# A change to a kernel

A Trainium2 kernel in Tile. Each change is traced through the code before it is run; then its result is given, and at the end why.

## The inputs

From the reference program:

~~~python
D_MODEL = 1024
BATCH = 1
SEQ = 256
DEPTH = 1
MEM_LEN = 256
DA_HEADS = 8
DA_DK = D_MODEL // (2 * DA_HEADS)
DA_DV = 2 * DA_DK
Q_BLOCK = 128
RET_HEADS = 4
RET_DV = D_MODEL // RET_HEADS
RET_DK = RET_DV // 2
RET_CHUNK = 128
MEM_HEADS = 4
MEM_DH = D_MODEL // MEM_HEADS
N_BRANCH = 3
BRANCH_W = D_MODEL
N_GROUPS = 4
EXPERTS_PER_GROUP = 4
N_EXPERTS = N_GROUPS * EXPERTS_PER_GROUP
EXPERT_TOPK = 2
D_FF_EXPERT = D_MODEL // 2
DEEPNORM_ALPHA = (2.0 * DEPTH) ** 0.25
DEEPNORM_BETA = (8.0 * DEPTH) ** -0.25
EPS = 1e-5
SPLIT_SIZES = (DA_HEADS * 2 * DA_DK, DA_HEADS * 2 * DA_DK, DA_HEADS * DA_DV,
               RET_HEADS * RET_DK, RET_HEADS * RET_DK, RET_HEADS * RET_DV, RET_HEADS * RET_DV,
               MEM_HEADS * MEM_DH, N_BRANCH * D_MODEL)
SPLIT_POINTS = tuple(int(v) for v in np.cumsum(SPLIT_SIZES)[:-1])
IN_WIDTH = int(sum(SPLIT_SIZES))
VALUE_SLOTS = (2, 5)
kernel_name = 'hybrid_diffattn_retention_memxattn_hmoe_deepnorm'
~~~

The reference program's inputs, by name, type and shape:

~~~text
x: float32 [1, 256, 1024]
mem: float32 [1, 256, 1024]
w_in: float32 [1, 1024, 10240]
b_gate: float32 [1, 3072]
w_mem_kv: float32 [1, 1024, 2048]
da_lambda: float32 [1, 4, 64]
da_norm_g: float32 [1, 128]
ret_gn_g: float32 [1, 1024]
ret_gn_b: float32 [1, 1024]
w_branch: float32 [1, 3, 1024, 1024]
w_o: float32 [1, 1024, 1024]
ln1_g: float32 [1, 1024]
ln1_b: float32 [1, 1024]
w_rg: float32 [1, 1024, 4]
b_rg: float32 [1, 4]
w_re: float32 [1, 1024, 16]
b_re: float32 [1, 16]
w1: float32 [1, 16, 1024, 512]
w3: float32 [1, 16, 1024, 512]
w2: float32 [1, 16, 512, 1024]
ln2_g: float32 [1, 1024]
ln2_b: float32 [1, 1024]
~~~

## The kernel

This version passes the check below. Parts that the changes do not touch are left out, as marked.

~~~python
import math
from contextlib import ExitStack
import concourse.bass as bass
import concourse.tile as tile
from concourse import mybir
from concourse._compat import with_exitstack
from concourse.masks import make_identity
F32 = mybir.dt.float32
F32R = mybir.dt.float32r
BF16 = mybir.dt.bfloat16
I32 = mybir.dt.int32
AF = mybir.ActivationFunctionType
OP = mybir.AluOpType
AX = mybir.AxisListType
PSUM = bass.MemoryType.PSUM
T, D = 256, 1024
KC = D // 128
NT = T // 128
ALPHA = 2.0 ** 0.25
EPS = 1e-5
LAM0 = 0.2
DA_H, RET_H, MEM_H = 8, 4, 4
NE = 16
FF = 512
SLOTS = 64
BIG = 1e30
RAW_BUFS = 7
HL_BUFS = 4
AHEAD = (5,) * 16
RW = (3, 4, 5)
G0 = (4, 6, 5, 7)
LO = 1
GATHER = (10, 13, 17, 21, 25, 28, 32, 34)
BACK = (37, 40, 45, 50)
BACK0 = (48, 50, 52, 56)
PROD = 8
WARM = (8, 8, 28)
FALLBACK = True
class Weights:
    def __init__(self, nc, pools, halves, plain=(), pieces={}):
        self.nc = nc
        self.raw_p, self.hl_p, self.region = pools
        self.halves = halves
        self.plain = set(plain)
        self.pieces = pieces
        self.n = 2 * len(halves)
        self.raw, self.hl, self.where = {}, {}, {}
        self.loaded = 0
        self.ready = 0
        self.copied = 0
        self.reach = self.n
        self.done = 0
        self.lent = set()
    def load(self, where=None, parts=1):
        if self.loaded == len(self.halves) or (where is not None and where not in self.lent):
            return
        i = self.loaded
        parts = self.pieces.get(i, parts)
        if where is None:
            t = self.raw_p.tile([128, 4, 512], F32, name="raw")
        else:
            t = self.region(where, [128, 4, 512], name="lraw")
        for v, src in self.halves[i]:
            d = v(t)
            n = src.shape[1]
            s = max(1, n // parts)
            for k in range(0, n, s):
                self.nc.sync.dma_start(d[:, k:k + s], src[:, k:k + s])
        self.raw[i], self.where[i] = t, where
        self.loaded += 1
    def lend(self, where):
        self.lent.add(where)
        self.load(where)
    def take_back(self, where):
        self.lent.discard(where)
    def free(self, i):
        del self.raw[i]
        self.load(self.where[i])
    def view(self, j):
        return self.raw[j // 2][:, 2 * (j % 2):2 * (j % 2) + 2, :]
    def copy(self, limit):
        while self.copied < min(self.n, self.done + self.reach) and len(self.hl) < limit and self.copied // 2 in self.raw:
            j = self.copied
            self.copied += 1
            if j // 2 in self.plain:
                continue
            hi = self.hl_p.tile([128, 2, 512], F32R, name="hi")
            lo = self.hl_p.tile([128, 2, 512], F32R, name="lo")
            self.nc.scalar.copy(hi, self.view(j))
            self.hl[j] = (hi, lo)
    def rest(self, count, eng=None):
        while self.ready < self.copied and count > 0:
            j = self.ready
            self.ready += 1
            if j // 2 in self.plain:
                continue
            count -= 1
            hi, lo = self.hl[j]
            (eng or self.nc.vector).tensor_sub(lo, self.view(j), hi)
            if j % 2 == 1:
                self.free(j // 2)
    def fill(self, limit):
        self.rest(self.n)
        while True:
            c = self.copied
            self.copy(min(limit, len(self.hl) + 1))
            self.rest(self.n)
            if self.copied == c:
                return
    def parts(self, j):
        return (self.view(j),) if j // 2 in self.plain else self.hl[j]
    def used(self, j):
        self.done = j + 1
        if j // 2 in self.plain:
            if j % 2 == 1:
                self.free(j // 2)
        else:
            del self.hl[j]
def half_views(w):
    v = w.rearrange("(k p) n -> p k n", p=128)
    n = v.shape[1]
    return [[(lambda t: t, v[:, i:i + 4, :])] for i in range(0, n, 4)]
def down_halves(w2):
    v = w2.rearrange("(k p) n -> p k n", p=128)
    return [[(lambda t: t.rearrange("p (k m) n -> p k (m n)", m=2), v[:, i:i + 2, :])] for i in range(0, 4, 2)]
# ... lines 126 to 145 left out
):
    nc = tc.nc
    ctx.enter_context(tc.manual_schedule())
    consts = ctx.enter_context(tc.tile_pool(name="consts", bufs=1))
    reg = ctx.enter_context(tc.tile_pool(name="reg", bufs=1))
    raw_p = ctx.enter_context(tc.tile_pool(name="rawp", bufs=RAW_BUFS))
    hl_p = ctx.enter_context(tc.tile_pool(name="hlp", bufs=HL_BUFS))
    work = ctx.enter_context(tc.tile_pool(name="work", bufs=2))
    tags = {"mp": ("wA", 3), "daz": ("wA", 3), "sig": ("wB", 3), "mpT": ("wB", 3), "daT": ("wC", 2), "dao": ("wC", 2),
            "daa": ("wD", 2)}
    def temp(shape, name, dt=F32):
        tag, bufs = tags[name]
        return work.tile(shape, dt, name=name, tag=tag, bufs=bufs)
    small = ctx.enter_context(tc.tile_pool(name="small", bufs=2))
    psum = ctx.enter_context(tc.tile_pool(name="psum", bufs=4, space=PSUM))
    def region(i, shape, dt=F32, name="r"):
        return reg.tile(shape, dt, name=f"{name}_{i}", tag=f"R{i}")
    def bank(tag, shape, bufs=4):
        t = psum.tile([128, 512], F32, name=tag, tag=tag, bufs=bufs)
        if shape is None:
            return t
        a, b = shape
        return t.rearrange("p (a b) -> p a b", a=a)
# ... lines 169 to 172 left out
    def block(w, c0):
        return half_views(w[:, c0:c0 + 512])
    def add(kind, g, src, c0):
        names.append((kind, g))
        halves.extend(block(src, c0))
# ... lines 178 to 199 left out
    halves += [wo_l[0], wo_r[0], wo_l[1], wo_r[1]]
    ups = [block(w1[0, e], 0) + block(w3[0, e], 0) for e in range(NE)]
    downs = [down_halves(w2[0, e]) for e in range(NE)]
    plain = []
    halves += ups[0]
    for e in range(NE):
        if e + 1 < NE:
            halves += ups[e + 1]
        plain += [len(halves) + h for h in range(2)]
        halves += downs[e]
    W = Weights(nc, (raw_p, hl_p, region), halves, plain, {len(halves) - 1: 2})
    cols_t = consts.tile([128, 24 + 8 + 8 + 1 + 16], F32, name="cols_t")
    mraw = raw_p.tile([128, KC, T], F32, name="raw")
    mv_ = memT.rearrange("(k p) t -> p k t", p=128)
    nc.sync.dma_start(mraw[:, 0:2], mv_[:, 0:2])
    W.load(parts=2)
    for k in range(2, KC, 2):
        nc.sync.dma_start(mraw[:, k:k + 2], mv_[:, k:k + 2])
    W.load(parts=2)
    xraw = raw_p.tile([128, KC, T], F32, name="raw")
    nc.sync.dma_start(xraw, xT.rearrange("(k p) t -> p k t", p=128))
    for _ in range(RAW_BUFS - 4):
        W.load()
    nc.scalar.dma_start(cols_t, cols)
    lam_t = temp([128, 4, 64], "daz")
    nc.scalar.dma_start(lam_t, bass.AP(tensor=da_lambda.tensor, offset=da_lambda.offset, ap=[[0, 128], [1, 256]]))
    br_t = consts.tile([128, 20], F32, name="br_t")
    nc.scalar.dma_start(br_t, bass.AP(tensor=b_r.tensor, offset=b_r.offset, ap=[[0, 128], [1, 20]]))
    def split_to(hi, lo, src, step):
        n = src.shape[1]
        for k in range(0, n, step):
            nc.scalar.copy(hi[:, k:k + step], src[:, k:k + step])
            nc.vector.tensor_sub(lo[:, k:k + step], src[:, k:k + step], hi[:, k:k + step])
    junk = consts.tile([128, 128], F32, name="junk")
    nc.gpsimd.memset(junk, 1.0)
    nc.scalar.activation(junk[:, 0:1], junk[:, 0:1], AF.Exp)
    mh = region(2, [128, KC, T], F32R, "mh")
    ml = region(3, [128, KC, T], F32R, "ml")
    split_to(mh[:, 0:2], ml[:, 0:2], mraw[:, 0:2], 2)
    W.fill(1)
    split_to(mh[:, 2:4], ml[:, 2:4], mraw[:, 2:4], 2)
    W.fill(2)
    split_to(mh[:, 4:8], ml[:, 4:8], mraw[:, 4:8], 2)
    W.fill(4)
    xh = region(0, [128, KC, T], F32R, "xh")
    xl = region(1, [128, KC, T], F32R, "xl")
    split_to(xh, xl, xraw, 2)
    del mraw, xraw
    W.load()
    W.load()
    W.fill(HL_BUFS)
    ident = consts.tile([128, 128], F32, name="ident")
    make_identity(nc, ident)
    fold = consts.tile([128, SLOTS], F32, name="fold")
    nc.vector.tensor_add(fold, ident[:, 0:SLOTS], ident[:, SLOTS:128])
    ident_r = consts.tile([128, 128], F32R, name="ident_r")
    nc.vector.tensor_copy(ident_r, ident)
    dist = reg.tile([128, 384], F32, name="dist", tag="dist")
    nc.gpsimd.iota(dist[:, 0:256], pattern=[[-1, 256]], base=128, channel_multiplier=1, allow_small_or_imprecise_dtypes=True)
    nc.gpsimd.affine_select(out=dist[:, 0:256], in_=dist[:, 0:256], pattern=[[-1, 256]], compare_op=OP.is_ge,
                            fill=BIG, base=128, channel_multiplier=1)
    nc.gpsimd.tensor_copy(dist[:, 256:384], dist[:, 128:256])
    rel = temp([128, 256], "daa")
    nc.gpsimd.iota(rel, pattern=[[1, 256]], base=0, channel_multiplier=-1, allow_small_or_imprecise_dtypes=True)
    nc.gpsimd.affine_select(out=rel, in_=rel, pattern=[[1, 256]], compare_op=OP.is_ge, fill=1e5, base=0,
                            channel_multiplier=-1)
    decay = reg.tile([128, RET_H, 256], F32, name="decay", tag="sel")
    for h in range(RET_H):
        nc.scalar.activation(decay[:, h, :], rel, AF.Exp, scale=math.log(1.0 - 2.0 ** (-5.0 - h)))
    before = consts.tile([128, 128], BF16, name="before")
    nc.gpsimd.memset(before, 1.0)
    nc.gpsimd.affine_select(out=before, in_=before, pattern=[[1, 128]], compare_op=OP.is_gt, fill=0.0, base=0,
                            channel_multiplier=-1)
    ones = consts.tile([128, 128], BF16, name="ones")
    nc.gpsimd.memset(ones, 1.0)
    lower = consts.tile([128, 4, 4], F32, name="lower")
    nc.gpsimd.memset(lower, 1.0)
    nc.gpsimd.affine_select(out=lower, in_=lower, pattern=[[1, 4], [-1, 4]], compare_op=OP.is_gt, fill=0.0, base=0,
                            channel_multiplier=0)
    mhalf = consts.tile([128, 2], F32, name="mhalf")
    nc.gpsimd.memset(mhalf, -0.5)
    slot1 = consts.tile([128, SLOTS], F32, name="slot1")
    nc.gpsimd.iota(slot1, pattern=[[1, SLOTS]], base=1, channel_multiplier=0, allow_small_or_imprecise_dtypes=True)
    lprod = temp([128, 2, 64], "daT")
    nc.vector.tensor_mul(lprod, lam_t[:, 0:4:2, :], lam_t[:, 1:4:2, :])
    lsum = small.tile([128, 2], F32, name="lsum", bufs=1)
    nc.vector.reduce_sum(lsum, lprod, axis=AX.X)
    lexp = small.tile([128, 2], F32, name="lexp", bufs=1)
    nc.scalar.activation(lexp, lsum, AF.Exp)
    neglam = consts.tile([128, 1], F32, name="neglam")
    nc.vector.tensor_sub(neglam, lexp[:, 1:2], lexp[:, 0:1])
    nc.vector.tensor_scalar(neglam, neglam, -LAM0, None, op0=OP.add)
    mm = {}
    def stationary(j, first, hi, lo, ah, al, k0):
        if first:
            mm[j // 4] = [bank("mm", (2, 256)) for _ in range(2)]
        for kk in range(2):
            k = k0 + kk
            for c in range(4):
                p = mm[j // 4][c // 2][:, c % 2, :]
                cs = slice(c * 128, c * 128 + 128)
                for i, (w, a) in enumerate(((hi, ah), (hi, al), (lo, ah))):
                    nc.tensor.matmul(p, w[:, kk, cs], a[:, k, :], start=(k == 0 and i == 0 and c % 2 == 0),
                                     stop=(k == KC - 1 and i == 2), skip_group_check=True)
    def moving(j, first, hi, lo, ah, al, k0):
        if first:
            mm[j // 4] = [bank("mm", None) for _ in range(2)]
        for kk in range(2):
            k = k0 + kk
            for t in range(NT):
                p = mm[j // 4][t]
                ts = slice(t * 128, t * 128 + 128)
                for i, (w, a) in enumerate(((hi, ah), (lo, ah), (hi, al))):
                    nc.tensor.matmul(p, a[:, k, ts], w[:, kk, :], start=(k == 0 and i == 0),
                                     stop=(k == KC - 1 and i == 2))
    R = {}
    R["mk"] = region(4, [128, KC, T], name="mk")
    R["mq"] = region(6, [128, KC, T], name="mq")
    R["mv"] = region(5, [128, NT, D], name="mv")
    def copy_out(dst, src, scale, eng):
        if eng == 0:
            nc.scalar.activation(dst, src, AF.Copy, scale=scale)
        elif scale == 1.0:
            nc.vector.tensor_copy(dst, src)
        else:
            nc.vector.tensor_scalar(dst, src, scale, None, op0=OP.mult)
    def evac_T(key, g, banks, scale):
        for i, p in enumerate(banks):
            c = 4 * g + 2 * i
            copy_out(R[key][:, c:c + 2, :], p, scale, i)
    def evac_rows(key, g, banks):
        for t, p in enumerate(banks):
            copy_out(R[key][:, t, 512 * g:512 * g + 512], p, 1.0, t)
    def evac(kind, g, banks):
# ... lines 334 to 358 left out
        elif kind[0] == "b":
            n = int(kind[1])
            for i, p in enumerate(banks):
                c = slice(4 * g + 2 * i, 4 * g + 2 * i + 2)
                if n == 2:
                    nc.vector.tensor_mul(R["merged"][:, c, :], R["gate"][:, c, :], p)
                else:
                    s = temp([128, 2, 256], "sig")
                    nc.vector.tensor_mul(s, R["gate"][:, c, :], p)
                    nc.vector.tensor_add(R["merged"][:, c, :], R["merged"][:, c, :], s)
                if n == 1:
                    nc.scalar.copy(R["oh"][:, c, :], R["merged"][:, c, :])
                    nc.vector.tensor_sub(R["ol"][:, c, :], R["merged"][:, c, :], R["oh"][:, c, :])
    side = {}
    def at(slot, f, *a):
        side.setdefault(slot, []).append((f, a))
    def rsqrt_eps(dst, src, scale=1.0):
        nc.vector.tensor_scalar(dst, src, scale, EPS, op0=OP.mult, op1=OP.add)
        nc.gpsimd.tensor_tensor(dst, dst, mhalf[:, 0:dst.shape[1]], op=OP.pow)
    M = {}
    def mem_scores(h, t):
        if t == 0:
            M[h, "s"] = bank("sd", (2, 256))
        for i in range(2):
            nc.tensor.matmul(M[h, "s"][:, t, :], R["mq"][:, 2 * h + i, t * 128:t * 128 + 128],
                             R["mk"][:, 2 * h + i, :], start=(i == 0), stop=(i == 1))
    def mem_max(h):
        s = M[h, "s"]
        st = M[h, "st"] = small.tile([128, 4, 2], F32, name="mst")
        nc.vector.reduce_max(st[:, 0, :], s, axis=AX.X)
        nc.vector.tensor_scalar(st[:, 1, :], st[:, 0, :], -1.0, None, op0=OP.mult)
    def mem_exp(h):
        s, st = M.pop((h, "s")), M[h, "st"]
        p = M[h, "p"] = temp([128, 2, 256], "mp")
        for t in range(NT):
            nc.scalar.activation(p[:, t, :], s[:, t, :], AF.Exp, bias=st[:, 1, t:t + 1], accum_out=st[:, 2, t:t + 1])
    def mem_norm(h):
        p, st = M[h, "p"], M.pop((h, "st"))
        nc.vector.reciprocal(st[:, 3, :], st[:, 2, :])
        for t in range(NT):
            nc.vector.tensor_scalar(p[:, t, :], p[:, t, :], st[:, 3, t:t + 1], None, op0=OP.mult)
    def mem_transpose(h):
        p = M.pop((h, "p"))
        b = bank("sd", (2, 256))
        for m in range(2):
            for t in range(NT):
                nc.tensor.transpose(b[:, m, t * 128:t * 128 + 128], p[:, t, m * 128:m * 128 + 128], ident)
        pT = temp([128, 2, 256], "mpT")
        nc.scalar.copy(pT, b)
        M[h, "pT"] = pT
    def mem_av(h, e):
        if e == 0:
            M[h, "y"] = bank("sd", (2, 256))
        for m in range(2):
            c = 256 * h + 128 * e
            nc.tensor.matmul(M[h, "y"][:, e, :], R["mv"][:, m, c:c + 128], M[h, "pT"][:, m, :],
                             start=(m == 0), stop=(m == 1))
        if e == 1:
            y = M.pop((h, "y"))
            if h == 0:
                R["ym"] = region(7, [128, KC, T], name="ym")
            nc.vector.tensor_copy(R["ym"][:, 2 * h:2 * h + 2, :], y)
    A = {}
    slopes = [2.0 ** (-8.0 * (h + 1.0) / DA_H) for h in range(DA_H)]
    def da_scores(h):
        s = [bank("sd", None) for _ in range(2)]
        for c in range(2):
            ps = slice(64 * c, 64 * c + 64)
            nc.tensor.matmul(s[c][:, 0:256], R["dq"][ps, h, 128:256], R["dk"][ps, h, :], start=True, stop=True)
        for c in range(2):
            ps = slice(64 * c, 64 * c + 64)
            nc.tensor.matmul(s[c][:, 256:384], R["dq"][ps, h, 0:128], R["dk"][ps, h, 0:128], start=True, stop=True)
        z = temp([128, 2, 384], "daz")
        for c in range(2):
            nc.vector.scalar_tensor_tensor(z[:, c, :], dist, -slopes[h], s[c][:, 0:384], op0=OP.mult, op1=OP.add)
        A[h, "z"] = z
    def da_max(h):
        z = A[h, "z"]
        st = A[h, "st"] = small.tile([128, 4, 4], F32, name="dst")
        nc.vector.reduce_max(st[:, 0, 0:2], z[:, :, 0:256], axis=AX.X)
        nc.vector.reduce_max(st[:, 0, 2:4], z[:, :, 256:384], axis=AX.X)
        nc.vector.tensor_scalar(st[:, 1, :], st[:, 0, :], -1.0, None, op0=OP.mult)
    def da_exp(h):
        z, st = A[h, "z"], A[h, "st"]
        for i in range(4):
            ks = slice(0, 256) if i < 2 else slice(256, 384)
            nc.scalar.activation(z[:, i % 2, ks], z[:, i % 2, ks], AF.Exp, bias=st[:, 1, i:i + 1],
                                 accum_out=st[:, 2, i:i + 1])
    def da_combine(h):
        z, st = A.pop((h, "z")), A.pop((h, "st"))
        nc.vector.reciprocal(st[:, 3, :], st[:, 2, :])
        nc.vector.tensor_scalar(st[:, 0, 0:4:2], st[:, 3, 1:4:2], neglam, None, op0=OP.mult)
        a = temp([128, 384], "daa")
        for t, ks in ((0, slice(0, 256)), (1, slice(256, 384))):
            nc.vector.tensor_scalar(a[:, ks], z[:, 1, ks], st[:, 0, 2 * t:2 * t + 1], None, op0=OP.mult)
            nc.vector.scalar_tensor_tensor(a[:, ks], z[:, 0, ks], st[:, 3, 2 * t:2 * t + 1], a[:, ks],
                                           op0=OP.mult, op1=OP.add)
        A[h, "a"] = a
    def da_transpose(h):
        a = A.pop((h, "a"))
        b = bank("sd", None)
        for i in range(3):
            nc.tensor.transpose(b[:, i * 128:i * 128 + 128], a[:, i * 128:i * 128 + 128], ident)
        aT = temp([128, 384], "daT")
        nc.scalar.copy(aT, b[:, 0:384])
        A[h, "aT"] = aT
    def da_av(h):
        aT = A.pop((h, "aT"))
        vs = slice(128 * h, 128 * h + 128)
        b = bank("sd", None)
        nc.tensor.matmul(b[:, 0:128], aT[:, 256:384], R["dv"][:, 0, vs], start=True, stop=True)
        for m in range(2):
            nc.tensor.matmul(b[:, 128:256], aT[:, 128 * m:128 * m + 128], R["dv"][:, m, vs], start=(m == 0),
                             stop=(m == 1))
        st = small.tile([128, 2], F32, name="dss")
        for t in range(NT):
            nc.scalar.activation(junk, b[:, 128 * t:128 * t + 128], AF.Square, accum_out=st[:, t:t + 1])
        A[h, "av"], A[h, "ss"] = b, st
    def da_rms(h):
        rs = A[h, "rs"] = small.tile([128, 2], F32, name="drs")
        rsqrt_eps(rs, A.pop((h, "ss")), 1.0 / 128)
    def da_scale(h):
        b, rs = A.pop((h, "av")), A.pop((h, "rs"))
        o = A[h, "o"] = temp([128, 2, 128], "dao")
        for t in range(NT):
            nc.vector.tensor_scalar(o[:, t, :], b[:, 128 * t:128 * t + 128], rs[:, t:t + 1], None, op0=OP.mult)
    def da_out(h):
        o = A.pop((h, "o"))
        b = bank("sd", None)
        for t in range(NT):
            nc.tensor.transpose(b[:, 128 * t:128 * t + 128], o[:, t, :], ident)
        if h == 0:
            R["yd"] = region(6, [128, KC, T], name="yd")
        nc.vector.tensor_scalar(R["yd"][:, h, :], b[:, 0:256], cols_t[:, 40:41], 1.0 - LAM0, op0=OP.mult, op1=OP.mult)
    G = {}
    def ret_scores(h):
        b = bank("sd", None)
        nc.tensor.matmul(b[:, 0:256], R["rk"][:, h, 0:128], R["rq"][:, h, :], start=True, stop=True)
        nc.tensor.matmul(b[:, 256:384], R["rk"][:, h, 128:256], R["rq"][:, h, 128:256], start=True, stop=True)
        s = temp([128, 384], "daa")
        nc.vector.tensor_mul(s[:, 0:256], b[:, 0:256], decay[:, h, :])
        nc.vector.tensor_mul(s[:, 256:384], b[:, 256:384], decay[:, h, 0:128])
        G[h, "s"] = s
    def ret_av(h):
# ... lines 503 to 508 left out
        mv = G[h, "mv"] = small.tile([128, 2, 2], F32, name="bnm")
        rs = G[h, "rs"] = small.tile([128, 2], F32, name="bnr")
        for t in range(NT):
            bs = small.tile([128, 6], F32, name="bns")
# ... lines 513 to 516 left out
    def ret_norm(h):
        b, mv, rs = G.pop((h, "av")), G.pop((h, "mv")), G.pop((h, "rs"))
        o = G[h, "o"] = temp([128, 2, 256], "mp")
        for t in range(NT):
            nc.vector.tensor_scalar(o[:, t, :], b[:, t, :], mv[:, t, 0:1], rs[:, t:t + 1], op0=OP.subtract,
                                    op1=OP.mult)
    def ret_out(h):
        o = G.pop((h, "o"))
        b = bank("sd", (2, 256))
        for e in range(2):
            for t in range(NT):
                nc.tensor.transpose(b[:, e, t * 128:t * 128 + 128], o[:, t, e * 128:e * 128 + 128], ident)
        if h == 0:
            R["yr"] = region(7, [128, KC, T], name="yr")
        for e in range(2):
            c = 2 * h + e
            nc.scalar.activation(R["yr"][:, c, :], b[:, e, :], AF.Identity, scale=cols_t[:, 24 + c:25 + c],
                                 bias=cols_t[:, 32 + c:33 + c])
    def late_loads():
        R["xt"] = region(5, [128, NT, D], name="xt")
        nc.gpsimd.dma_start(R["xt"], x[0].rearrange("(t p) d -> p t d", p=128))
        R["ln1"] = region(4, [128, 2, D], name="ln1")
        nc.gpsimd.dma_start(R["ln1"], bass.AP(tensor=ln.tensor, offset=ln.offset, ap=[[0, 128], [1, 2 * D]]))
        R["wr"] = temp([128, KC, 20], "daa")
        nc.gpsimd.dma_start(R["wr"], w_r.rearrange("(k p) n -> p k n", p=128))
    wsum = consts.tile([128, 2, 20], F32, name="wsum")
    def router_scale():
        wrg = R["wrg"] = reg.tile([128, KC, 2, 20], F32, name="wrg", tag="dist")
        for n in range(2):
            c = 41 + 8 * n
            nc.vector.tensor_mul(wrg[:, :, n, :], R["wr"], cols_t[:, c:c + 8, None].to_broadcast([128, KC, 20]))
    def router_sums():
        b = bank("sd", None)
        nc.gpsimd.memset(junk, 1.0)
        for k in range(KC):
            nc.tensor.matmul(b[:, 0:40], junk, R["wrg"][:, k].rearrange("p a n -> p (a n)"), start=(k == 0),
                             stop=(k == KC - 1))
        nc.vector.tensor_copy(wsum, b[:, 0:40].rearrange("p (a n) -> p a n", a=2))
        nc.vector.tensor_add(wsum[:, 1, :], wsum[:, 1, :], br_t)
    slot = {}
    for gi, (kind, g) in enumerate(names):
        slot[kind, g] = 4 * gi
    def done(kind, g):
        return slot[kind, g] + 4
    for h in range(MEM_H):
        s = done("mv", 0) + 4 * h if h < 2 else done("mv", 1) + 4 * (h - 2)
        at(s, mem_scores, h, 0)
        at(s + 1, mem_scores, h, 1)
# ... lines 565 to 570 left out
    for h in range(DA_H):
        s = done("dv", 0) + 3 * h if h < 4 else done("dv", 1) + 3 * (h - 4)
        for d, f in enumerate((da_scores, da_max, da_exp, da_combine, da_transpose, da_av, da_rms, da_scale, da_out)):
            at(s + d, f, h)
# ... lines 575 to 578 left out
    at(slot["b0", 0], late_loads)
    at(slot["g1", 0], router_scale)
    at(slot["g1", 0] + 2, router_sums)
    def split_y(key, k):
        if k == 0:
            R["fh"] = region(8, [128, KC, T], F32R, name="fh")
            R["fl"] = region(9, [128, KC, T], F32R, name="fl")
        src = R[key]
        nc.scalar.copy(R["fh"][:, k:k + 2, :], src[:, k:k + 2, :])
        nc.vector.tensor_sub(R["fl"][:, k:k + 2, :], src[:, k:k + 2, :], R["fh"][:, k:k + 2, :])
    for key, b in (("ym", "b2"), ("yd", "b0"), ("yr", "b1")):
        for i in range(4):
            at(slot[b, 0] - 7 + i, split_y, key, 2 * i)
    def start_group(kind, g):
# ... lines 593 to 605 left out
        elif kind == "b1":
            R["oh"] = region(0, [128, KC, T], F32R, "oh")
            R["ol"] = region(1, [128, KC, T], F32R, "ol")
    nproj = 4 * len(names)
    for j in range(nproj):
        kind, g = names[j // 4]
        first = j % 4 == 0
        if first:
            start_group(kind, g)
        hi, lo = W.parts(j)
        if kind[0] == "m" and kind != "mq":
            ah, al = mh, ml
        elif kind[0] == "b":
            ah, al = R["fh"], R["fl"]
        else:
            ah, al = xh, xl
        f = moving if kind in ("mv", "dv", "rv") else stationary
        f(j, first, hi, lo, ah, al, 2 * (j % 4))
        W.used(j)
        if j % 4 == 3:
            evac(kind, g, mm.pop(j // 4))
        W.fill(HL_BUFS)
        for fn, a in side.pop(j, []):
            fn(*a)
    assert not side
    xt, ln1, wrg = R["xt"], R["ln1"], R["wrg"]
    z = [[bank("mm", None) for _ in range(2)] for _ in range(NT)]
    x1 = region(6, [128, NT, D], name="x1")
    x1h = region(8, [128, NT, D], F32R, "x1h")
    x1l = region(9, [128, NT, D], F32R, "x1l")
    preT = region(2, [128, KC, T], name="preT")
    L = small.tile([128, NT, 20], F32, name="L", bufs=1)
    def wo_mm(i, t):
        hi, lo = W.parts(nproj + i)
        hf = (i // 2) % 2
        for kk in range(2):
            k = 4 * (i // 4) + 2 * (i % 2) + kk
            ts = slice(t * 128, t * 128 + 128)
            for n, (w, a) in enumerate(((hi, R["oh"]), (lo, R["oh"]), (hi, R["ol"]))):
                nc.tensor.matmul(z[t][hf], a[:, k, ts], w[:, kk, :], start=(k == 0 and n == 0),
                                 stop=(k == KC - 1 and n == 2))
    def ln_stats(src, prep=None):
        st = small.tile([128, 2, 6], F32, name="lnst")
        mv = small.tile([128, 2], F32, name="lnmv")
        rs = small.tile([128, 1], F32, name="lnrs")
        for h in range(2):
            if prep:
                prep(h)
            nc.vector.bn_stats(st[:, h, :], src[h])
        nc.vector.bn_aggr(mv, st)
        rsqrt_eps(rs, mv[:, 1:2])
        return mv, rs
    def halves_of(a):
        return [a[:, 0:512], a[:, 512:1024]]
    def ln1_stats(t):
        v = halves_of(xt[:, t])
        return ln_stats(v, lambda h: nc.vector.scalar_tensor_tensor(v[h], v[h], ALPHA, z[t][h], op0=OP.mult, op1=OP.add))
    lb = [None, None]
    def pre_T(t, h):
        b = bank("sd", (4, 128))
        for i in range(4):
            k = 4 * h + i
            nc.tensor.transpose(b[:, i, :], xt[:, t, k * 128:k * 128 + 128], ident)
        nc.scalar.copy(preT[:, 4 * h:4 * h + 4, t * 128:t * 128 + 128], b)
    def raw_logits(t, h):
        if h == 0:
            lb[t] = bank("sd", None)
        for k in range(4 * h, 4 * h + 4):
            nc.tensor.matmul(lb[t][:, 0:20], preT[:, k, t * 128:t * 128 + 128], wrg[:, k, 0, :], start=(k == 0),
                             stop=(k == KC - 1))
    def logits(t, mv, rs):
        nrs = small.tile([128, 1], F32, name="nrs")
        nc.vector.tensor_scalar(nrs, rs, -1.0, None, op0=OP.mult)
        q = small.tile([128, 20], F32, name="lq")
        nc.vector.scalar_tensor_tensor(q, wsum[:, 0, :], mv[:, 0:1], lb[t][:, 0:20], op0=OP.mult, op1=OP.subtract)
        nc.vector.scalar_tensor_tensor(L[:, t, :], q, nrs, wsum[:, 1, :], op0=OP.mult, op1=OP.add)
    def warm(n):
        wp = bank("sd", None)
        for i in range(n):
            nc.tensor.matmul(wp[:, 0:128], ones, ones, start=True, stop=True)
    nc.scalar.activation(junk[:, 0:1], cols_t[:, 0:1], AF.Exp)
    nc.vector.tensor_scalar(junk, ident, ALPHA, None, op0=OP.mult)
    for i in range(4):
        for t in range(NT):
            wo_mm(i, t)
        W.used(nproj + i)
        W.fill(HL_BUFS)
    for r in (7, 3):
        W.lend(r)
    W.take_back(3)
    for i in range(4, 8):
        wo_mm(i, 0)
    g1, b1 = halves_of(ln1[:, 0]), halves_of(ln1[:, 1])
    s0 = ln1_stats(0)
    d, v = halves_of(x1[:, 0]), halves_of(xt[:, 0])
    for h in range(2):
        nc.vector.scalar_tensor_tensor(d[h], v[h], s0[0][:, 0:1], g1[h], op0=OP.subtract, op1=OP.mult)
    for h in range(2):
        nc.vector.scalar_tensor_tensor(d[h], d[h], s0[1], b1[h], op0=OP.mult, op1=OP.add)
    for i in range(4, 8):
        wo_mm(i, 1)
        W.used(nproj + i)
        if i == 5:
            pre_T(0, 0)
        elif i == 6:
            pre_T(0, 1)
            raw_logits(0, 0)
        if i < 6:
            W.copy(HL_BUFS)
            W.rest(1, nc.gpsimd)
    W.lend(0)
    W.lend(1)
    raw_logits(0, 1)
    def x1_parts(t, h, eng):
        hs = slice(512 * h, 512 * h + 512)
        nc.scalar.copy(x1h[:, t, hs], x1[:, t, hs])
        if eng:
            eng.tensor_sub(x1l[:, t, hs], x1[:, t, hs], x1h[:, t, hs])
    x1_parts(0, 0, None)
    x1_parts(0, 1, nc.gpsimd)
    s1 = ln1_stats(1)
    logits(0, *s0)
    nc.vector.tensor_sub(x1l[:, 0, 0:512], x1[:, 0, 0:512], x1h[:, 0, 0:512])
    acc = [None, None]
    def acc_init(t):
        acc[t] = [bank("mm", None) for _ in range(2)]
        for h in range(2):
            nc.tensor.matmul(acc[t][h], junk, x1[:, t, 512 * h:512 * h + 512], start=True, stop=True)
    pre_T(1, 0)
    warm(WARM[0])
    pre_T(1, 1)
    raw_logits(1, 0)
    raw_logits(1, 1)
    acc_init(0)
    shift1 = small.tile([128, 1], F32, name="shift")
    nc.vector.scalar_tensor_tensor(shift1, s1[0][:, 0:1], -1.0, s1[1], op0=OP.mult, op1=OP.mult)
    d, v = halves_of(x1[:, 1]), halves_of(xt[:, 1])
    W.copy(HL_BUFS)
    nc.scalar.activation(d[0], v[0], AF.Identity, scale=s1[1], bias=shift1)
    logits(1, *s1)
    nc.gpsimd.tensor_mul(d[0], d[0], g1[0])
    nc.gpsimd.tensor_add(d[0], d[0], b1[0])
    W.copy(HL_BUFS)
    x1_parts(1, 0, nc.gpsimd)
    warm(WARM[1])
    def st_tile(shape, name, dt=F32):
        return small.tile(shape, dt, name=name, bufs=1)
    Lg = L.rearrange("p t (g i) -> p (t g) i", i=4)
    vi = Lg[:, :, :, None].to_broadcast([128, 10, 4, 4])
    vj = Lg[:, :, None, :].to_broadcast([128, 10, 4, 4])
    gt = temp([128, 10, 4, 4], "daT")
    eq = temp([128, 10, 4, 4], "daa")
    nc.vector.tensor_tensor(eq, vj, vi, op=OP.is_equal)
    nc.vector.tensor_tensor(gt, vj, vi, op=OP.is_gt)
    nc.vector.tensor_mul(eq, eq, lower[:, None, :, :].to_broadcast([128, 10, 4, 4]))
    nc.vector.tensor_add(gt, gt, eq)
    rank = st_tile([128, NT, 5, 4], "rank")
    nc.vector.reduce_sum(rank.rearrange("p t g i -> p (t g) i"), gt, axis=AX.X)
    goh = st_tile([128, NT, 4], "goh")
    nc.vector.tensor_scalar(goh, rank[:, :, 0, :], 0.0, None, op0=OP.is_equal)
    Am = st_tile([128, NT, 4, 4], "Am", BF16)
    for t in range(NT):
        nc.vector.scalar_tensor_tensor(Am[:, t], rank[:, t, 1:5, :], 2.0, goh[:, t, :, None].to_broadcast([128, 4, 4]),
                                       op0=OP.is_lt, op1=OP.mult)
    Af = Am.rearrange("p t g e -> p t (g e)")
    pb = bank("sd", None)
    nc.tensor.matmul(pb[:, 0:16], before, Af[:, 0, :], start=True, stop=True)
    nc.tensor.matmul(pb[:, 16:32], ones, Af[:, 0, :], start=True, stop=False)
    nc.tensor.matmul(pb[:, 16:32], before, Af[:, 1, :], start=False, stop=True)
    nc.tensor.matmul(pb[:, 32:48], ones, Af[:, 0, :], start=True, stop=False)
    nc.tensor.matmul(pb[:, 32:48], ones, Af[:, 1, :], start=False, stop=True)
    warm(WARM[2])
    place = consts.tile([128, NT, NE], F32, name="place")
    nc.vector.scalar_tensor_tensor(place, pb[:, 0:32].rearrange("p (t e) -> p t e", t=NT), 1.0, Af, op0=OP.add,
                                   op1=OP.mult)
    counts = consts.tile([128, NE + 1], I32, name="counts")
    Cw = consts.tile([128, NT, NE, 2], F32R, name="Cw")
    cnt_f = st_tile([128, NE + 1], "cnt_f")
    nc.vector.tensor_copy(cnt_f[:, 0:NE], pb[:, 32:48])
    Q = {}
    def weights_1():
        gmax = st_tile([128, NT], "gmax")
        nc.vector.reduce_max(gmax, L[:, :, 0:4], axis=AX.X)
        o = temp([128, 2, NT, 4, 4], "dao")
        for t in range(NT):
            for n in range(2):
                nc.vector.scalar_tensor_tensor(o[:, n, t], rank[:, t, 1:5, :], float(n),
                                               goh[:, t, :, None].to_broadcast([128, 4, 4]), op0=OP.is_equal,
                                               op1=OP.mult)
        of = Q["o"] = o.rearrange("p n t g e -> p n t (g e)")
        gex = Q["gex"] = st_tile([128, NT, 4], "gex")
        nc.vector.tensor_sub(gex, L[:, :, 0:4], gmax[:, :, None].to_broadcast([128, NT, 4]))
        nc.scalar.activation(gex, gex, AF.Exp)
        ev = Q["ev"] = temp([128, 2, NT, 16], "dao")
        for n in range(2):
            nc.vector.tensor_mul(ev[:, n], of[:, n], L[:, :, 4:20])
        top = st_tile([128, 2, NT], "top")
        nc.vector.reduce_sum(top, ev, axis=AX.X)
        e2 = Q["e2"] = st_tile([128, NT], "e2")
        nc.vector.tensor_sub(e2, top[:, 1], top[:, 0])
        nc.scalar.activation(e2, e2, AF.Exp)
    def weights_2():
        nc.vector.reduce_max(cnt_f[:, NE:], cnt_f[:, 0:NE], axis=AX.X)
        gsum = st_tile([128, NT], "gsum")
        nc.vector.reduce_sum(gsum, Q["gex"], axis=AX.X)
        nc.vector.tensor_copy(counts, cnt_f)
        den = st_tile([128, NT], "den")
        nc.vector.scalar_tensor_tensor(den, Q["e2"], 1.0, gsum, op0=OP.add, op1=OP.mult)
        cc = Q["cc"] = st_tile([128, 2, NT], "cc")
        nc.vector.reciprocal(cc[:, 0], den)
        nc.vector.tensor_mul(cc[:, 1], cc[:, 0], Q["e2"])
    def weights_3():
        of, ev, cc = Q["o"], Q["ev"], Q["cc"]
        for n in range(2):
            nc.vector.tensor_mul(ev[:, n], of[:, n], cc[:, n, :, None].to_broadcast([128, NT, 16]))
        nc.vector.tensor_add(ev[:, 0], ev[:, 0], ev[:, 1])
        nc.vector.tensor_copy(Cw[:, :, :, 0], ev[:, 0])
        nc.vector.tensor_sub(Cw[:, :, :, 1], ev[:, 0], Cw[:, :, :, 0])
    B = {}
    def batch_select(key, entries):
        s = reg.tile([128, NT, 4, 2, SLOTS], F32R, name="sel", tag="sel")
        if entries[0][0] != entries[1][0]:
            e0 = entries[0][0]
            for t in range(NT):
                nc.vector.tensor_tensor(s[:, t, :, 0, :], slot1[:, None, :].to_broadcast([128, 4, SLOTS]),
                                        place[:, t, e0:e0 + 4, None].to_broadcast([128, 4, SLOTS]), op=OP.is_equal)
        else:
            for i, (e, base) in enumerate(entries):
                q = small.tile([128, NT], F32, name="plc")
                nc.vector.tensor_scalar(q, place[:, :, e], -float(base), None, op0=OP.add)
                nc.vector.tensor_tensor(s[:, :, i, 0, :], slot1[:, None, :].to_broadcast([128, NT, SLOTS]),
                                        q[:, :, None].to_broadcast([128, NT, SLOTS]), op=OP.is_equal)
        B[key, "S"] = s
    pair_regions = (2, 4, 3)
    def batch_gather(key, i):
        if (key, "xg", 0) not in B:
            for n in range(2):
                r = pair_regions[(2 * key + n) % 3]
                B[key, "xg", n] = region(r, [128, KC, 2, 2, SLOTS], F32R, "xg")
        k0, part = 2 * (i // 2), i % 2
        src = x1l if part else x1h
        s = B[key, "S"]
        b = bank("sd", (2, 256))
        for kk in range(2):
            k = k0 + kk
            for t in range(NT):
                nc.tensor.matmul(b[:, kk, :], src[:, t, k * 128:k * 128 + 128], s[:, t, :, 0, :], start=(t == 0),
                                 stop=(t == 1))
        v = b.rearrange("p k (e s) -> p k e s", e=4)
        for n in range(2):
            dst = B[key, "xg", n][:, k0:k0 + 2, :, part, :]
            if key == 0 and n == 1 and i in G0:
                nc.vector.tensor_copy(dst, v[:, :, 2 * n:2 * n + 2, :])
            else:
                nc.scalar.copy(dst, v[:, :, 2 * n:2 * n + 2, :])
    c_ring = st_tile([128, 8], "cring")
    def batch_dup(key):
        for t in range(NT):
            nc.gpsimd.tensor_copy(B[key, "S"][:, t, :, 1, :], B[key, "S"][:, t, :, 0, :])
    def batch_back(key, i, e):
        s = B[key, "S"].rearrange("p t e a s -> p t e (a s)")
        b = bank("sd", None)
        for t in range(NT):
            nc.tensor.matmul(b[:, t * 128:t * 128 + 128], s[:, t, i, :], ident_r, start=True, stop=True)
        for t in range(NT):
            nc.tensor.matmul(b[:, 256:258], s[:, t, i, :], Cw[:, t, e, :], start=(t == 0), stop=(t == 1))
        B[key, "ST", i] = E["st"][:, 4 * (key % 2) + i, :]
        nc.scalar.copy(B[key, "ST", i], b[:, 0:256])
        n = 4 * (key % 2) + i
        B[key, "c", i] = c_ring[:, n:n + 1]
        nc.vector.reduce_sum(B[key, "c", i], b[:, 256:258], axis=AX.X)
    y_ring = region(5, [128, 2, 2, 512], F32R, "y")
    E = {"ny": 0}
    def up(wq, j0, key, i, name, extra=None):
        p = bank("sd", None)
        for q in range(4):
            ws = wq.parts(j0 + q)
            for kk in range(2):
                k = 2 * q + kk
                a = B[key, "xg", i // 2][:, k, i % 2].rearrange("p a s -> p (a s)")
                for n, w in enumerate(ws):
                    nc.tensor.matmul(p, a, w[:, kk, :], start=(k == 0 and n == 0), stop=(k == KC - 1 and n == 1))
            wq.used(j0 + q)
            if q == 3:
                r = temp([128, 512], name)
                nc.scalar.copy(r, p)
            if extra:
                extra(q)
            wq.fill(HL_BUFS)
        return r
    def fold_T(p, r, n):
        for f in range(4):
            nc.tensor.matmul(p[:, f, 64 * n:64 * n + 64], r[:, f * 128:f * 128 + 128], fold, start=True, stop=True)
    def hidden(p):
        sh = temp([128, 4, SLOTS], "dao")
        hm = temp([128, 4, SLOTS], "daa")
        def product():
            nc.scalar.activation(sh, p[:, :, 0:SLOTS], AF.Silu)
            nc.vector.tensor_mul(hm, sh, p[:, :, SLOTS:128])
        return hm, product
    def down(wq, j0, hm, c, extra=None):
# ... lines 907 to 909 left out
        for k in range(4):
# ... lines 911 to 915 left out
            if k == 3:
                nc.scalar.activation(y[:, 0], p, AF.Copy, scale=c)
                nc.vector.scalar_tensor_tensor(y[:, 1], p, c, y[:, 0], op0=OP.mult, op1=OP.subtract)
            if extra:
                extra(k)
            wq.fill(HL_BUFS)
        return y
    def scatter(y, st):
        for t in range(NT):
            for n in range(2):
                for m in range(2):
                    rs = slice(64 * m, 64 * m + 64)
                    nc.tensor.matmul(acc[t][m], st[rs, t * 128:t * 128 + 128], y[rs, n, :], start=False, stop=True,
                                     skip_group_check=True)
    late = {}
    def when(e, s, f, *a):
        late.setdefault(12 * e + s, []).append((f, a))
    def pieces(e, s0):
        def f(q):
            for fn, a in late.pop(12 * e + s0 + q, []):
                fn(*a)
        return f
    for b in range(4):
        first = 4 * b - 4
        if b:
            when(first, 9, batch_select, b, [(4 * b + i, 0) for i in range(4)])
            for i, n in enumerate(GATHER):
                when(first, n, batch_gather, b, i)
            when(first, 30, batch_dup, b)
        for i in range(4):
            when(first, (BACK if b else BACK0)[i], batch_back, b, i, 4 * b + i)
    batch_select(0, [(i, 0) for i in range(4)])
    nc.vector.scalar_tensor_tensor(d[1], v[1], s1[0][:, 0:1], g1[1], op0=OP.subtract, op1=OP.mult)
    nc.vector.scalar_tensor_tensor(d[1], d[1], s1[1], b1[1], op0=OP.mult, op1=OP.add)
    x1_parts(1, 1, nc.vector)
    for i in (0, 2, 1, 3):
        batch_gather(0, i)
    W.rest(LO)
    for i in (4, 6, 5, 7):
        batch_gather(0, i)
    batch_dup(0)
    W.fill(HL_BUFS)
    for s, f in zip(RW, (weights_1, weights_2, weights_3)):
        when(-1, s, f)
    j = nproj + 8
    def last_init():
        acc_init(1)
        E["st"] = region(6, [128, 8, T], F32R, "st")
    def up_both(wq, j0, key, i, early, extra=(None, None)):
        r = up(wq, j0, key, i, "mp", extra[0])
        p = bank("sd", (4, 128))
        for f, a in early:
            f(*a)
        fold_T(p, r, 0)
        r = up(wq, j0 + 4, key, i, "mpT", extra[1])
        fold_T(p, r, 1)
        return p
    hid, product = hidden(up_both(W, j, 0, 0, [(last_init, ())], (pieces(-1, 0), pieces(-1, 4))))
    j += 8
    product()
    prev = None
    for e in range(NE):
        W.reach = AHEAD[e]
        nxt = None
        if e + 1 < NE:
            n = (e + 1) // 4, (e + 1) % 4
            pT = up_both(W, j, *n, [(scatter, prev)] if prev else [], (pieces(e, 0), pieces(e, 4)))
            j += 8
            nxt, product = hidden(pT)
            when(e, PROD, product)
        if e == 13:
            ln2 = region(2, [128, 2, D], name="ln2")
            nc.gpsimd.dma_start(ln2, bass.AP(tensor=ln.tensor, offset=ln.offset + 2 * D, ap=[[0, 128], [1, 2 * D]]))
        y = down(W, j, hid, B[e // 4, "c", e % 4], pieces(e, 8))
        j += 4
        if e + 1 == NE:
            scatter(*prev)
        prev = (y, B[e // 4, "ST", e % 4])
        hid = nxt
    scatter(*prev)
    assert j == W.n and not late
    if FALLBACK:
        most = nc.values_load(counts[0:1, NE:NE + 1], min_val=0, max_val=T)
        with tc.If(most > SLOTS, preferred_fallthrough_block=False):
            for e in range(NE):
                cnt = nc.values_load(counts[0:1, e:e + 1], min_val=0, max_val=T)
                with tc.If(cnt > SLOTS, preferred_fallthrough_block=False):
# ... lines 1003 to 1009 left out
                    for i in range(1, 4):
                        wq = Weights(nc, (raw_p, hl_p, region), ups[e] + downs[e], (4, 5))
                        for _ in range(RAW_BUFS):
                            wq.load()
                        wq.fill(HL_BUFS)
                        hid, product = hidden(up_both(wq, 0, key, i, ()))
                        product()
# ... lines 1017 to 1020 left out
    shift = small.tile([128, 1], F32, name="shift")
    nc.vector.scalar_tensor_tensor(shift, s0[0][:, 0:1], -1.0, s0[1], op0=OP.mult, op1=OP.mult)
    s1 = ln_stats(acc[1])
    def half(h):
        return slice(512 * h, 512 * h + 512)
    for h in range(2):
        nc.scalar.activation(acc[0][h], acc[0][h], AF.Identity, scale=s0[1], bias=shift)
        nc.vector.tensor_mul(f[:, 0, half(h)], acc[0][h], ln2[:, 0, half(h)])
        nc.gpsimd.tensor_add(f[:, 0, half(h)], f[:, 0, half(h)], ln2[:, 1, half(h)])
        nc.sync.dma_start(out[0, 0:128, half(h)], f[:, 0, half(h)])
    for h in range(2):
        nc.vector.scalar_tensor_tensor(acc[1][h], acc[1][h], s1[0][:, 0:1], ln2[:, 0, half(h)], op0=OP.subtract,
                                       op1=OP.mult)
        nc.vector.scalar_tensor_tensor(f[:, 1, half(h)], acc[1][h], s1[1], ln2[:, 1, half(h)], op0=OP.mult, op1=OP.add)
        nc.scalar.dma_start(out[0, 128:256, half(h)], f[:, 1, half(h)])
def kernel(**inputs):
# ... lines 1037 to 1052 left out
    for name, a in feeds.items():
        a = np.ascontiguousarray(a)
        arrays[f"in_{name}_dram"] = a
        args.append(nc.dram_tensor(f"in_{name}_dram", a.shape, mybir.dt.from_np(a.dtype), kind="ExternalInput").ap())
    args.append(nc.dram_tensor("out_0_dram", (1, T, D), F32, kind="ExternalOutput").ap())
# ... lines 1058 to 1062 left out
~~~

## The check

Each version is built for the chip and then run in the instruction-level simulator with its race detector on. The run must end, and the outputs must be finite and agree with the reference within bounds. A version can fail by a data race, a semaphore race, a deadlock, NaN or inf, wrong values, a read of memory that it has not written, or a refusal by the build. The simulator fills memory that was never written with NaN and refuses most reads of bytes that still belong to an earlier tile. Tile gives a tile its slot at its first write; tiles of one tag take their slots in the order in which the code first writes them, while other ready work may be reordered; a deadlock over slots is found when the kernel is built.

## Change 1, to the kernel above

~~~diff
--- before.py
+++ after.py
@@ -24,12 +24,13 @@
 FF = 512
 SLOTS = 64
 BIG = 1e30
-RAW_BUFS = 7
+RAW_BUFS = 8
 HL_BUFS = 4
 AHEAD = (5,) * 16
 RW = (3, 4, 5)
 G0 = (4, 6, 5, 7)
 LO = 1
+POOL = (0, 1, 4, 6)
 GATHER = (10, 13, 17, 21, 25, 28, 32, 34)
 BACK = (37, 40, 45, 50)
 BACK0 = (48, 50, 52, 56)
@@ -43,6 +44,7 @@
         self.halves = halves
         self.plain = set(plain)
         self.pieces = pieces
+        self.pool = ()
         self.n = 2 * len(halves)
         self.raw, self.hl, self.where = {}, {}, {}
         self.loaded = 0
@@ -88,7 +90,7 @@
             lo = self.hl_p.tile([128, 2, 512], F32R, name="lo")
             self.nc.scalar.copy(hi, self.view(j))
             self.hl[j] = (hi, lo)
-    def rest(self, count, eng=None):
+    def rest(self, count):
         while self.ready < self.copied and count > 0:
             j = self.ready
             self.ready += 1
@@ -96,7 +98,8 @@
                 continue
             count -= 1
             hi, lo = self.hl[j]
-            (eng or self.nc.vector).tensor_sub(lo, self.view(j), hi)
+            eng = self.nc.gpsimd if j in self.pool else self.nc.vector
+            eng.tensor_sub(lo, self.view(j), hi)
             if j % 2 == 1:
                 self.free(j // 2)
     def fill(self, limit):
@@ -252,8 +255,6 @@
     make_identity(nc, ident)
     fold = consts.tile([128, SLOTS], F32, name="fold")
     nc.vector.tensor_add(fold, ident[:, 0:SLOTS], ident[:, SLOTS:128])
-    ident_r = consts.tile([128, 128], F32R, name="ident_r")
-    nc.vector.tensor_copy(ident_r, ident)
     dist = reg.tile([128, 384], F32, name="dist", tag="dist")
     nc.gpsimd.iota(dist[:, 0:256], pattern=[[-1, 256]], base=128, channel_multiplier=1, allow_small_or_imprecise_dtypes=True)
     nc.gpsimd.affine_select(out=dist[:, 0:256], in_=dist[:, 0:256], pattern=[[-1, 256]], compare_op=OP.is_ge,
@@ -629,6 +630,7 @@
             fn(*a)
     assert not side
     xt, ln1, wrg = R["xt"], R["ln1"], R["wrg"]
+    W.pool = [nproj + 8 + i for i in POOL]
     z = [[bank("mm", None) for _ in range(2)] for _ in range(NT)]
     x1 = region(6, [128, NT, D], name="x1")
     x1h = region(8, [128, NT, D], F32R, "x1h")
@@ -685,12 +687,15 @@
             nc.tensor.matmul(wp[:, 0:128], ones, ones, start=True, stop=True)
     nc.scalar.activation(junk[:, 0:1], cols_t[:, 0:1], AF.Exp)
     nc.vector.tensor_scalar(junk, ident, ALPHA, None, op0=OP.mult)
+    late_t = reg.tile([128, 192], F32R, name="late", tag="dist")
+    ident_r = late_t[:, 0:128]
+    nc.vector.tensor_copy(ident_r, ident)
     for i in range(4):
         for t in range(NT):
             wo_mm(i, t)
         W.used(nproj + i)
         W.fill(HL_BUFS)
-    for r in (7, 3):
+    for r in (3, 7):
         W.lend(r)
     W.take_back(3)
     for i in range(4, 8):
@@ -712,7 +717,7 @@
             raw_logits(0, 0)
         if i < 6:
             W.copy(HL_BUFS)
-            W.rest(1, nc.gpsimd)
+            W.rest(1)
     W.lend(0)
     W.lend(1)
     raw_logits(0, 1)
@@ -723,6 +728,7 @@
             eng.tensor_sub(x1l[:, t, hs], x1[:, t, hs], x1h[:, t, hs])
     x1_parts(0, 0, None)
     x1_parts(0, 1, nc.gpsimd)
+    W.copy(3)
     s1 = ln1_stats(1)
     logits(0, *s0)
     nc.vector.tensor_sub(x1l[:, 0, 0:512], x1[:, 0, 0:512], x1h[:, 0, 0:512])
@@ -740,8 +746,8 @@
     shift1 = small.tile([128, 1], F32, name="shift")
     nc.vector.scalar_tensor_tensor(shift1, s1[0][:, 0:1], -1.0, s1[1], op0=OP.mult, op1=OP.mult)
     d, v = halves_of(x1[:, 1]), halves_of(xt[:, 1])
-    W.copy(HL_BUFS)
     nc.scalar.activation(d[0], v[0], AF.Identity, scale=s1[1], bias=shift1)
+    nc.vector.scalar_tensor_tensor(d[1], v[1], s1[0][:, 0:1], g1[1], op0=OP.subtract, op1=OP.mult)
     logits(1, *s1)
     nc.gpsimd.tensor_mul(d[0], d[0], g1[0])
     nc.gpsimd.tensor_add(d[0], d[0], b1[0])
@@ -779,7 +785,7 @@
     nc.vector.scalar_tensor_tensor(place, pb[:, 0:32].rearrange("p (t e) -> p t e", t=NT), 1.0, Af, op0=OP.add,
                                    op1=OP.mult)
     counts = consts.tile([128, NE + 1], I32, name="counts")
-    Cw = consts.tile([128, NT, NE, 2], F32R, name="Cw")
+    Cw = late_t[:, 128:192].rearrange("p (t e n) -> p t e n", t=NT, e=NE)
     cnt_f = st_tile([128, NE + 1], "cnt_f")
     nc.vector.tensor_copy(cnt_f[:, 0:NE], pb[:, 32:48])
     Q = {}
@@ -945,7 +951,6 @@
         for i in range(4):
             when(first, (BACK if b else BACK0)[i], batch_back, b, i, 4 * b + i)
     batch_select(0, [(i, 0) for i in range(4)])
-    nc.vector.scalar_tensor_tensor(d[1], v[1], s1[0][:, 0:1], g1[1], op0=OP.subtract, op1=OP.mult)
     nc.vector.scalar_tensor_tensor(d[1], d[1], s1[1], b1[1], op0=OP.mult, op1=OP.add)
     x1_parts(1, 1, nc.vector)
     for i in (0, 2, 1, 3):
~~~

### Trace

1. Hunks in order.
 - `RAW_BUFS` 7→8: one more 8 KiB slot of tag "raw". `POOL` is new.
 - `self.pool = ()`, and `rest` drops `eng`: the `lo` subtraction goes to gpsimd for the listed `j`, else to vector.
 - `ident_r` leaves `consts`.
 - `W.pool` is set after the projections.
 - `late_t`, 192 F32R, pool `reg`, tag "dist", is written by `tensor_copy(ident_r, ident)` before the `wo_mm` loop.
 - The lend order becomes (3, 7).
 - `W.rest(1)` has no engine argument, `W.copy(3)` is added, and the first later `W.copy(HL_BUFS)` is removed.
 - The first `d[1]` operation moves up.
 - `Cw` becomes columns 128:192 of `late_t`.

2. Space, since an 8 KiB slot is added. The Trainium skill's SBUF page gives about 208 KiB usable, about 212,800 bytes.
 - raw 8×8192 = 65536. hi and lo 2×4×4096 = 32768.
 - reg: R0 to R9 81920, sel 4096, dist 1536, together 87552.
 - work: wA 3×3072 = 9216, wB 3×2048 = 6144, wC 3072, wD 3072, together 21504.
 - These make 207360.
 - consts, rounded to 32 bytes: 256+96+512+512+256+256+256+64+32+256+32+160+128+96 = 2912.
 - small, from the printed tiles: about 1984.
 - The total is 212256, or about 550 bytes under. Keeping `ident_r` (512) and `Cw` (256) would have gone over. Omitted lines could add a small tile, but nothing printed overflows.

3. Initial loads: do they exceed eight raw slots? mraw 1, two loads, xraw 1, then `RAW_BUFS - 4` = 4 loads, total 8. After the last read of mraw and xraw, two `W.load()` calls follow. The count fits.

4. Lend order. After `wo_mm` i=3 and `fill`, entries 4 to 7 of wo are copied and subtracted, so all four wo halves are freed. Eight raw slots hold ups[0] (4) and ups[1] (4). The next halves are the two of downs[0]: region 3 gets the first, region 7 the second. Does region 3 empty before `xg` of key 1 needs it? `pair_regions[(2*1+0)%3]` is region 3, and its first write is in `batch_gather(1, 0)` at slot 10, the `extra` call of k=2 in `down` for e=0. The first down half covers k=0 and 1. The body of `down` is partly left out, but `used` frees a plain half at odd j, and k=1 precedes slot 10. With the old order, region 3 would hold the second half, needed until k=3. The swap suits the new depth, and `take_back(3)` stops a reload.

5. `rest` on gpsimd: `tensor_sub(lo, view, hi)` touches only SBUF, so gpsimd is legal. `W.pool` is nproj+8+{0,1,4,6}. At i=4 and i=5 `W.copy` makes j = nproj+8 and nproj+9, and `rest(1)` sends both to gpsimd, as before. A fallback `Weights` has `pool = ()`, so vector serves it.

6. `W.copy(3)`: after i=7 `hl` holds nproj+8 and nproj+9, so one more is copied (nproj+10). Its raw half is in ups[0]. The remaining `W.copy(HL_BUFS)` copies nproj+11. `W.rest(LO)` subtracts nproj+10 and `fill` does the remainder. Hi needs four slots and the wo ones are done. Nothing blocks.

7. Moved `d[1]`: it reads `v[1]`, `s1[0]` and `g1[1]`, all written earlier, and writes `x1[:, 1, 512:1024]`, whose earlier accessors are none. The second operation, with `b1[1]`, still precedes `x1_parts(1, 1, ...)`. Region 4 (`ln1`) is overwritten by `xg` only in `batch_gather(0, ...)`, later in the code. This is sound.

8. Views of `late_t`: 2·16·2 = 64, matching 128:192. Both users (`batch_back`) take F32R operands as before. `ident_r` is written once and `Cw` in `weights_3` at slot 5 of e=-1, before the `BACK0` slot 48. The bytes are defined before they are read, if the tile can be placed.

9. Can it be placed? Pool `reg` has `bufs=1`, so tag "dist" has one slot. Tenants in order: `dist` (last read in the da scores), `wrg` from `router_scale` (`tag="dist"`), then `late_t`. When does `wrg` end? `router_sums` reads it, but so does `raw_logits`: `nc.tensor.matmul(lb[t][:, 0:20], preT[...], wrg[:, k, 0, :], ...)`. The calls are `raw_logits(0, 0)` at i=6 of the second wo loop, `raw_logits(0, 1)` after it, and `raw_logits(1, 0)` and `(1, 1)` later still. Each comes after `nc.vector.tensor_copy(ident_r, ident)`, the first write of `late_t`. That write must wait for the release of `wrg`, which waits for all its accessors, the last being `raw_logits(1, 1)`.

10. Does the last accessor need anything behind that copy on vector? `raw_logits(1, 1)` reads `preT`, filled from `pre_T(1, 1)`, which transposes `xt[:, 1]`. `ln1_stats(1)` writes `xt[:, 1]` with `nc.vector.scalar_tensor_tensor(v[h], v[h], ALPHA, z[t][h], ...)`. `ln1_stats(0)` has the same relation to the first call. Both stand after the `ident_r` copy on the vector queue. So: the copy waits for `wrg` release → `raw_logits` → `pre_T` → `ln1_stats` on vector → the copy. If the vector queue keeps the order of the code, a waiting copy holds all later vector work.

11. Could the scheduler let `ln1_stats` pass the copy? Other ready work may be reordered in general, and then the cycle would open, because nothing before `batch_back` reads `ident_r`. But the kernel enters `tc.manual_schedule()`, whose name and use point to engine order as written. Steps 3, 4 and 7 fit that: each tile sharing a slot is first written after its predecessor's last read in the code. `late_t` is the only printed tile that breaks this pattern. Could the write go through early instead? Then `raw_logits` would read bytes that are no longer `wrg`'s. Slot release forbids that, so the cycle is what appears.

12. Weighing. Space fits narrowly, the lend order is right and the pool subtractions are legal. The fault is `late_t` taking the only "dist" slot while four later `raw_logits` calls still need `wrg`. It depends on no timing and is met while slots are allocated at build. The remaining doubt is whether manual scheduling still permits vector work to pass the copy. The forecast is a deadlock over the "dist" slot.

Verdict before the run: it deadlocks (chance of passing: 11 in 100).

### Result

The version deadlocked.

~~~text
DeadlockException: Deadlock detected!
Tile late_4240 (needed by I-4241, InstTensorCopy from kernel.py::692) is waiting for a slot of tag 'dist' of pool 'reg' (bufs=1); all of that tag's slots are held by wrg_3731.
Tile raw_4274 (needed by I-4275, InstDMACopy from kernel.py::70) is waiting for a slot of tag 'raw' (without tag= or offset=, a tile's tag is its name) of pool 'rawp' (bufs=8); all of that tag's slots are held by raw_3762, raw_3843, raw_3907, raw_3969, raw_4031, raw_4099, raw_4159, raw_4227.
Tile hi_4358 (needed by I-4360, InstTensorCopy from kernel.py::91) is waiting for a slot of tag 'hi' (without tag= or offset=, a tile's tag is its name) of pool 'hlp' (bufs=4); all of that tag's slots are held by hi_4254, hi_4270, hi_4288, hi_4304.
If the tiles on a line above must be live at the same time, raise bufs= for their tag or give some of them another tag.
  line 1063, in kernel: with tile.TileContext(nc) as tc:
~~~

## Trying a fix

Steps 9 and 10 found it: I-4241, the `ident_r` copy, needs a slot for `late_4240` that `wrg_3731` holds. The raw_4274 and hi_4358 waits follow behind it. The first write of `late_t` can follow `raw_logits(1, 1)` and precede `weights_3`; the `Cw` line does.

~~~diff
--- before.py
+++ after.py
@@ -688,7 +688,4 @@
     nc.scalar.activation(junk[:, 0:1], cols_t[:, 0:1], AF.Exp)
     nc.vector.tensor_scalar(junk, ident, ALPHA, None, op0=OP.mult)
-    late_t = reg.tile([128, 192], F32R, name="late", tag="dist")
-    ident_r = late_t[:, 0:128]
-    nc.vector.tensor_copy(ident_r, ident)
     for i in range(4):
         for t in range(NT):
@@ -786,4 +783,7 @@
                                    op1=OP.mult)
     counts = consts.tile([128, NE + 1], I32, name="counts")
+    late_t = reg.tile([128, 192], F32R, name="late", tag="dist")
+    ident_r = late_t[:, 0:128]
+    nc.vector.tensor_copy(ident_r, ident)
     Cw = late_t[:, 128:192].rearrange("p (t e n) -> p t e n", t=NT, e=NE)
     cnt_f = st_tile([128, NE + 1], "cnt_f")
~~~

At the new place every `raw_logits` call precedes the copy, and `logits(1, *s1)` already made vector wait for them, so `wrg` can release its slot. `batch_back` and `weights_3` run later and find both views defined. No bytes are added. The eighth raw slot's load order remains as a risk that the deadlock may have hidden; the printed counts favour a pass. Chance of passing: 87 in 100.

The patched version passed the check.

The run confirms that the deadlock is gone and that the space and the eighth raw slot hold in the check; the patched version was not run on a chip. The patch cures the fault and keeps every part of the change, giving up only the early `ident_r` copy, which nothing reads before `batch_back`. That the raw and hi waits stood behind that copy is likely, since none shows once it is moved.

## Why change 1 failed

The deciding rule is that a `bufs=1` slot passes on only after the last access of the tile in it, so, where `tc.manual_schedule()` keeps the engine order as written, the next tile's first write may not stand ahead of work which that access needs on the same engine. It comes from the message and the code. Before the change `ident_r` and `Cw` had their own tiles in `consts`, and 'dist' passed only from `dist` to `wrg`.

On a chip. The build stops while the instructions are being ordered, so no program exists and nothing reaches a chip.

The trace in hindsight. The forecast was right, by the right cause. Steps 9 and 10 decided it. Step 11 rested on a guess about `tc.manual_schedule()`; the reported deadlock supports it.

Step 9 is false in "at i=6 of the second wo loop": `raw_logits(0, 0)` stands in the third loop that calls `wo_mm`, the one with `wo_mm(i, 1)`. The order against the copy, and so the forecast, is unchanged.

Step 2's small total and step 4's slot for `down` rest on left-out lines. The patched version keeps that layout and passed.

To carry over. When a tile moves from its own storage into a shared tag with `bufs=1`, check that no access of the tile holding the slot needs, directly or through other engines, work that is queued behind the new tile's first write on that write's engine. Placing the first write after the holder's last access in the code, as the patch does, is a simple way to meet this.
